# A change to a kernel

A Trainium2 kernel in raw Bass. Each change is traced through the code before it is run; then its result is given, and at the end why.

## The inputs

From the reference program:

~~~python
D_MODEL = 2048
BATCH = 1
SEQ = 256
DEPTH = 1
D_RNN = 2048
RNN_BLOCKS = 16
RNN_BLOCK_W = D_RNN // RNN_BLOCKS
CONV_W = 4
LRU_C = 8.0
HEAD_DIM = 128
HEADS_PER_GROUP = 8
DILATED_GROUPS = ((128, 1), (512, 4), (2048, 16))
N_GROUPS = len(DILATED_GROUPS)
N_ATTN_HEADS = N_GROUPS * HEADS_PER_GROUP
D_QKV = N_ATTN_HEADS * HEAD_DIM
D_ATTN_OUT = HEADS_PER_GROUP * HEAD_DIM
ATTN_BLOCK = 128
ROPE_THETA = 500000.0
ROT_DIM = HEAD_DIM // 4
NORM_EPS = 1e-6
SPLIT_SIZES = (D_RNN, D_RNN, D_QKV, D_QKV, D_QKV, D_ATTN_OUT, D_MODEL, D_MODEL)
D_IN_TOTAL = 2 * D_RNN + 3 * D_QKV + D_ATTN_OUT + 2 * D_MODEL
DEPTH_2 = 2
CHUNK = 64
Q_BLOCK = 128
EPS = 1e-6
N_BRANCH = 3
BRANCH_WIDTH = D_MODEL // 2
A_NOPE = 128
A_ROPE = 64
A_V = 128
A_HEADS = BRANCH_WIDTH // A_V
A_Q_RANK = D_MODEL // 4
A_KV_RANK = D_MODEL // 8
A_ROPE_THETA = 10000.0
B_DK = 64
B_DV = 128
B_HEADS = BRANCH_WIDTH // B_DV
B_ROT = B_DK // 4
B_ROPE_THETA = 500000.0
C_DH = 128
C_LEFT_CHUNKS = 8
def setup_inputs(seed=0):
    out = dict(first_inputs(seed))
    for name, value in second_inputs(seed + 1).items():
        if name != "x":
            out[name + "_2"] = value
    return out
def setup_inputs(seed=0):
    import zlib
    import numpy as np
    out = dict(_drawn_inputs(seed))
    spreads = {}
    factors = {'b_rg': 8.0,
     'b_ig': 8.0,
     'ln_post_g': 3.62,
     'g_pre_2': 6.128,
     'a_g_cq_2': 8.0,
     'a_g_ckv_2': 8.0,
     'a_g_q_2': 8.0,
     'a_g_k_2': 8.0,
     'b_g_q_2': 8.0,
     'b_g_k_2': 8.0,
     'b_lam_2': 3.01,
     'b_g_sub_2': 8.0,
     'c_g_q_2': 8.0,
     'c_g_k_2': 8.0,
     'c_rel_bias_2': 6.784}
    for name, (base, spread) in spreads.items():
        noise = np.random.default_rng([zlib.crc32(name.encode()), seed]).standard_normal(out[name].shape)
        drawn = base * np.exp(spread * noise) if base else spread * noise
        out[name] = jnp.asarray(drawn.astype(out[name].dtype))
    for name, factor in factors.items():
        out[name] = (out[name] * factor).astype(out[name].dtype)
    return out
~~~

## The kernel

This version passes the check below. Parts that the changes do not touch are left out, as marked.

~~~python
from contextlib import ExitStack
import numpy as np
import concourse.bass as bass
from concourse import mybir
F32 = mybir.dt.float32
F32R = mybir.dt.float32r
ALU = mybir.AluOpType
ACT = mybir.ActivationFunctionType
AX = mybir.AxisListType
P = 128
S = 256
D = 2048
NT = D // P
UC = 2048
# ... lines 15 to 17 left out
SM = S + P
# ... lines 19 to 35 left out
ROT_HALF = {"1": 16, "B": 8}
T_C, T_S, T_R, T_M, N_TAB = 0, 256, 512, 640, 640 + 1152
T_RG = T_M + 384
def events(text):
    out = []
    for word in text.split():
        what = word.rstrip("0123456789-")
        first, _, last = word[len(what):].partition("-")
        out += [(what, j) for j in range(int(first or 0), int(last or first or 0) + 1)]
    return out
EVENTS = {
    "1": events("u12-15 s0 u16-17 t0 u18 s1 u19-20 p0 t1 u21 p1 u22-23"),
    "A": events("u0-2 h6 rot norm h7-8 s h9-10 t0-1 h11 p0-1"),
    "B": events("u0-4 norm u5-6 s0 u7-8 t0 s1 u9 p0 h20 t1 h21 p1 h22 n0-1 h23"),
# ... lines 50 to 64 stand in the diff
SIDE = {
    "RX": {4: AGAIN, 10: FIRST | FIFTH, 11: FIRST | FIFTH, 12: FIRST},
    "RG": {4: FIRST, 8: FIRST, 12: FIRST, 16: FIRST, 22: AGAIN, 24: AGAIN},
    "1": {16: FIRST, 18: FIRST, 19: FIRST, 21: FIRST, 22: FIRST},
    "A": {1: FIRST, 3: FIRST | FIFTH, 4: FIFTH, 5: FIFTH},
    "B": {5: FIRST, 7: FIRST, 9: FIRST, 10: FIRST | FIFTH, 11: FIRST | FIFTH},
    "C": {5: FIRST, 7: FIRST, 9: FIRST, 10: FIRST, 11: FIRST},
    "head": [{0: FIRST, 3: FIRST, 8: AGAIN, 12: FIRST, 14: FIRST}, {1: FIFTH, 2: AGAIN, 8: AGAIN, 12: FIRST, 14: FIRST}],
}
MAPS = {"1": 3, "A": 1, "B": 2, "C": 1}
SCALE = {"1": 128 ** -0.5, "A": 192 ** -0.5, "B": 64 ** -0.5, "C": 128 ** -0.5}
UNITS = {"1": 24, "A": 6, "B": 12, "C": 12}
def units(kind):
    return UNITS[kind]
def chunk_of_unit(kind):
    if kind == "A":
        return {0: [0], 2: [1, 2], 3: [3], 5: [4]}
    return {j: [j // 2] for j in range(1, units(kind), 2)}
CHUNKS = {"1": 12, "A": 5, "B": 6, "C": 6}
# ... lines 84 to 89 left out
LU = {"A": 16}
LC = {"A": 8}
LU_BR, LC_BR = {}, {}
for _k, _n in (("A", "B"), ("B", "C"), ("C", None)):
# ... lines 94 to 97 left out
LU_WO, LC_WO = LU_BR["C"] + 8, LC_BR["C"] + 8
LU_N, LC_N = LU_WO + 16, LC_WO + 8
PI = {"A": 0, "B": 1, "C": 2}
# ... lines 101 to 109 left out
class Steps:
    def __init__(self, eng, sem):
        self.eng, self.sem, self.base, self.n = eng, sem, 0, 0
    def done(self, ins):
        ins.then_inc(self.sem, 1)
        self.n += 1
        self.eng.wait_ge(self.sem, self.base + self.n)
# ... lines 117 to 124 left out
def build(nc, xT, w_in, w_gate, w_rnn, w_att, w_o, w_in2, w_uq, w_ukv, w_br, w_out2,
          vec1, vec2, blam, consts, tabs, bias_c, outT):
    ctx = ExitStack()
    with ctx:
        def sb(name, cols, dt=F32):
            return ctx.enter_context(nc.sbuf_tensor(name, [P, cols], dt))
        def sem(name):
            return ctx.enter_context(nc.semaphore(name))
        raw = sb("raw", 2 * UC)
        hl = sb("hl", HL, F32R)
# ... lines 135 to 141 stand in the diff
        corr = sb("corr", 2 * 512)
        cst = sb("cst", 3 * P)
        tab = sb("tab", N_TAB)
# ... lines 145 to 150 stand in the diff
        def part(j, e, h, a=0, n=UC // 2):
            first = j % 2 * SLOT + (LO_AT if e else HI_AT) + h * UC // 2 + a
            return hl[:, first:first + n]
        h3 = hT[:, :].rearrange("p (t n) -> p t n", n=512)
        u3 = uT[:, :].rearrange("p (t n) -> p t n", n=512)
        x3 = xres[:, :].rearrange("p (t n) -> p t n", n=S)
        m3 = mix[:, :].rearrange("p (t n) -> p t n", n=S)
# ... lines 158 to 168 left out
        v_l = w3[:, 24:26, :]
        sums_of_r = {"B": u3[:, 15, P:2 * P], "C": u3[:, 15, 0:P]}
        squares_a = [slice(0, 3), slice(3, 5)]
        sq_parts = [u3[:, 8 + 2 * h:10 + 2 * h, :].rearrange("p a (b n) -> p (a b) n", b=2) for h in range(2)]
# ... lines 173 to 178 left out
        v_1 = w3[:, 18:24, :].rearrange("p (t g) n -> p t g n", t=2)
# ... lines 180 to 187 left out
        raw_landed = [[sem(f"raw_landed{j}{h}") for h in range(2)] for j in range(2)]
        x_landed = [sem(f"x_landed{q}") for q in range(4)]
        vec_landed, cst_landed, tab_landed, rw_landed, lam_landed, out_stored = (
            sem(n) for n in ("vec_landed", "cst_landed", "tab_landed", "rw_landed", "lam_landed", "out_stored"))
        hi_done, lo_done, half_done = sem("hi_done"), sem("lo_done"), sem("half_done")
        corr_copied, evac_done = sem("corr_copied"), sem("evac_done")
        bank_done, bank_copied, bank_stored = sem("bank_done"), sem("bank_copied"), sem("bank_stored")
        act_steps, dve_steps = sem("act_steps"), sem("dve_steps")
        n_sq, n_sum, n_mean, n_rs, n_val, n_hi, h_ready = (
            sem(n) for n in ("n_sq", "n_sum", "n_mean", "n_rs", "n_val", "n_hi", "h_ready"))
        x_ready, n_last, y_scaled, hp_hi, hp_ready = (
            sem(n) for n in ("x_ready", "n_last", "y_scaled", "hp_hi", "hp_ready"))
        x_first, first_landed, first_hi, first_lo = (
            sem(n) for n in ("x_first", "first_landed", "first_hi", "first_lo"))
        rc_tap, rc_conv, rc_mm, rc_sig, rc_a2, rc_e, rc_root, rc_ix, rc_scan, rc_gs, rc_val, rc_hi, ru_ready = (
            sem(n) for n in ("rc_tap", "rc_conv", "rc_mm", "rc_sig", "rc_a2", "rc_e", "rc_root", "rc_ix", "rc_scan",
                             "rc_gs", "rc_val", "rc_hi", "ru_ready"))
        sp_exp, sp_done, sp_y = sem("sp_exp"), sem("sp_done"), sem("sp_y")
        g_sig = sem("g_sig")
        z_sig, sq_hi, sq_ready, ones_ready, norm_done, r_ready, rot_done, qk_ready = (
            sem(n) for n in ("z_sig", "sq_hi", "sq_ready", "ones_ready", "norm_done", "r_ready", "rot_done", "qk_ready"))
# ... lines 209 to 214 stand in the diff
            sem(n) for n in ("a_sq", "a_sum", "a_rs", "a_val", "a_hi", "a_ready", "a_rot", "kr_ready"))
        a_sq_hi = sem("a_sq_hi")
        a_part, rope_r, roped, a_summed = sem("a_part"), sem("rope_r"), sem("roped"), sem("a_summed")
        rope_gain = sem("rope_gain")
        kr_landed = [[sem(f"kr_landed{j}{h}") for h in range(2)] for j in range(2)]
        lam_prod, lam_exp = sem("lam_prod"), sem("lam_exp")
        merged, mix_hi, mix_ready = sem("merged"), sem("mix_hi"), sem("mix_ready")
# ... lines 222 to 230 left out
        rec_dve = schedule("conv0 || conv1 | e0 ix0 | conv2 | b0 scan0 e1 ix1 | conv3 | ix2 | e2 b1 scan1 | "
                           "ix3 b2 scan2 | e3 out0 | b3 scan3 lo0 | out1 | out2 lo1 | out3 lo2 | lo3")
# ... lines 233 to 245 left out
        def score_bank(kind, e):
            return e if kind in "AC" else 0
        def score_cols(kind, e):
            return (sc_1 if kind == "1" else sc_l)[:, SM * score_bank(kind, e):][:, 0:SM * MAPS[kind]]
        def transposed(kind, e):
            if kind == "1":
                return pa3[:, 0:3, 0:SM], pt_1.rearrange("p (m n) -> p m n", m=3)
# ... lines 253 to 258 stand in the diff
            n = 2 * score_bank(kind, e)
            return nmax_[:, n:], lsum_[:, n:], rsum_[:, n:]
        def softmax_parts(kind, e):
            nm = MAPS[kind]
            sc = score_cols(kind, e)
            if kind == "1":
                maps = sc.rearrange("p (m n) -> p m n", m=nm)
                return [maps[:, :, 0:S], maps[:, :, S:SM]]
            return [sc[:, SM * m + a:SM * m + b] for m in range(nm) for a, b in ((0, S), (S, SM))]
        @block.sync
        def _(sp):
            def load(u, j, src, n=UC, apart=None, halves=(0, 1)):
                k, half = src.shape[0] // (2 * P), src.shape[0] // 2
                for h in halves:
                    sp.wait_ge(lo_done, 2 * u + h + 1)
                    a = j % 2 * UC + h * (apart or n // 2)
                    sp.dma_start(raw[:, a:a + n // 2].rearrange("p (k n) -> p k n", k=k),
                                 src[half * h:half * h + half, :].rearrange("(k p) n -> p k n", p=P))\
# ... lines 277 to 340 left out
            for l in range(2):
# ... lines 342 to 345 left out
                for c, col in enumerate(cols):
                    for j in range(2):
                        if c == 3:
                            src = w_in2[bass.ds(l * D + 1024 * j, 1024), bass.ds(col, 64)]
                            dst = raw[:, j * UC:j * UC + UC].rearrange("p (h n) -> p h n", h=2)[:, :, 0:512]\
# ... lines 351 to 397 left out
            for c in range(NCH - 1):
                sp.wait_ge(evac_done, C_L + 2 * LC_N - NCH + c + 3)
# ... lines 400 to 402 left out
            sp.wait_ge(evac_done, C_L + 2 * LC_N + 2)
# ... lines 404 to 406 left out
        def _(pe):
            def mm(out, lhsT, rhs, start, stop):
                return nc.tensor.matmul(out, lhsT, rhs, start=start, stop=stop, skip_group_check=True)
# ... lines 410 to 451 left out
            def opening(u0, c0, tiles_ready, first_parts, weights_parts=None, summed=None):
                for q in range(4):
                    wh, wl = split_view(q % 2, CH)
                    for h in range(2):
                        if weights_parts is None or (q, h) != (0, 0):
                            pe.wait_ge(lo_done, 2 * (u0 + q) + h + 5)
                        if q == 0:
                            pe.wait_ge(evac_done, c0 + h + 1)
# ... lines 460 to 470 left out
            def unit(u, j, c, cj, op, first, last, form="f", subs=2, ready=None, halves=(0, 1), first_parts=None, side=()):
# ... lines 472 to 477 left out
                for h in halves:
                    pe.wait_ge(lo_done, 2 * u + h + 5)
                    if first and h == 0 and c is not None:
                        pe.wait_ge(evac_done, c + 1)
# ... lines 482 to 543 left out
            def recurrence_gates(q):
                pe.wait_ge(rc_conv, q + 1)
                pe.wait_ge(rw_landed, 32 * (q // 2 + 1))
                for k in range(4):
# ... lines 548 to 550 left out
                    for j in range(2):
                        w = xres[:, (8 + 4 * j) * S:(12 + 4 * j) * S]
                        ins = nc.tensor.matmul(pa3[:, k, j * S:j * S + S], w[:, t * P:t * P + P], x3[:, t, :],
                                               start=True, stop=True, skip_group_check=True)
# ... lines 555 to 559 left out
            for c in range(2, NCH):
                for j in range(2):
                    unit(U_RX + 2 * c + j, j, C_RX + c, c, u3 if c < RAW_CHUNKS else h3, j == 0, j == 1,
# ... lines 563 to 569 left out
            product(U_YR, C_YR, u3, lambda q: pe.wait_ge(ru_ready, 1 + q))
            def rotate():
                nc.tensor.matmul(pa3[:, 3, 0:S], tab[:, T_RG:T_RG + P], qk_l[:, 2, :], start=True, stop=True,
                                 skip_group_check=True).then_inc(rot_done, 1)
            def squares_sum(kind, l):
                pe.wait_ge(ones_ready, l + 1)
                if kind == "A":
                    for h in range(2):
                        mm(pa3[:, 2, 0:S], sums_of_r["B"], sq_a[h][:, 2, :], h == 0, h == 1)
                for b in range(2):
                    for h in range(2):
                        part = sq_a[h][:, 3 * b:3 * b + 2, :].rearrange("p t n -> p (t n)") if kind == "A" else \
                            u3[:, 8 + 2 * h + b, :]
                        ins = mm(pa3[:, b, :], sums_of_r["B" if kind == "B" else "C"], part, h == 0, h == 1)
                ins.then_inc(norm_done, 1)
            def scores_with_rope(l, p):
                def piece(e, tq, a, b, start, stop):
                    nk = P if tq == 0 else S
                    out = pa3[:, e, S:S + P] if tq == 0 else pa3[:, e, 0:S]
                    return nc.tensor.matmul(out, a[:, tq * P:tq * P + P], b[:, 0:nk], start=start, stop=stop,
                                            skip_group_check=True)
# ... lines 591 to 601 left out
            def scores(kind, e):
                blocks = [(m, tq) for m in range(MAPS[kind]) for tq in (0, 1)]
                if kind == "B":
                    blocks = [(0, 1), (1, 1), (0, 0), (1, 0)]
                for m, tq in blocks:
# ... lines 607 to 609 left out
                    else:
                        h = slice(64 * m, 64 * m + 64) if kind == "B" else slice(0, P)
                        a, b = qk_l[h, e, q], qk_l[h, 2 + e, 0:nk]
                    out = pa3[:, bank, 0:S] if tq else pa3[:, bank, S:S + P]
                    ins = nc.tensor.matmul(out, a, b, start=True, stop=True, skip_group_check=True)
                ins.then_inc(scores_done, 1)
            def transposes(kind, e):
                sc, (out, _) = score_cols(kind, e), transposed(kind, e)
                for m in range(3 if kind == "1" else 1):
                    for b, col in enumerate((S, 0, P)):
                        ins = nc.tensor.transpose(out[:, m, b * P:b * P + P], sc[:, SM * m + col:SM * m + col + P],
                                                  ident)
                ins.then_inc(tr_done, 1)
# ... lines 623 to 634 stand in the diff
                mm(out, xh, yl, False, False)
                return mm(out, xl, yh, False, stop)
            def queries(b, u):
                wh, wl = apart_view(0, 768)
                for out, a in ((pg3[:, b, 0:S], 0), (pg3[:, b, S:], P), (pg3[:, b + 1, 0:S], 2 * P)):
                    for k in range(4):
                        w = [x[k // 2][:, k % 2 * 384 + a:k % 2 * 384 + a + P] for x in (wh, wl)]
                        ins = three_terms(out, *w, u3[:, 8 + k, 0:S], u3[:, 8 + k, S:], k == 0, k == 3)
                ins.then_inc(half_done, 2)
            def keys_and_values(b, u):
                wh, wl = apart_view(0, 512)
                for e in range(2):
                    for k in range(2):
                        w = [x[k][:, S * e:S * e + P] for x in (wh, wl)]
                        ins = three_terms(pg3[:, b, e * S:e * S + S], *w, u3[:, 12 + k, 0:S], u3[:, 12 + k, S:], k == 0, k == 1)
                ins.then_inc(a_part, 1)
                vh, vl = ([x.rearrange("p (e n) -> p e n", e=2)[:, :, P:S] for x in w] for w in (wh, wl))
                for t in range(2):
                    for k in range(2):
                        xh, xl = (u3[:, 12 + k, a + t * P:a + t * P + P] for a in (0, S))
                        ins = three_terms(pg3[:, b + 1, t * S:t * S + S], xh, xl, vh[k], vl[k], k == 0, k == 1)
                ins.then_inc(half_done, 2)
            def pair(kind, l, p, u, c, bank=0):
                pi = pi_of(kind, l, p)
# ... lines 659 to 662 left out
                for what, j in EVENTS[kind]:
                    if kind == "A" and what in "uh":
                        n, halves = (j, (0, 1)) if what == "u" else (j // 2, (j % 2,))
                        near, far = bank, 2 - bank
                        if n == 0:
                            pe.wait_ge(a_ready, l + 1)
                            pe.wait_ge(lo_done, 2 * u + 6)
                            pe.wait_ge(evac_done, c + 1)
                            queries(near, u)
                        elif n == 2:
                            pe.wait_ge(lo_done, 2 * (u + 2) + 6)
                            pe.wait_ge(evac_done, c + 3)
                            keys_and_values(near, u)
                        else:
                            cc, at = (3, far) if n < 4 else (4, near)
                            if n in (1, 4) and 0 in halves:
                                pe.wait_ge(evac_done, c + (2 if n == 1 else 5))
                            unit(u + n, n, None, at // 2, h3, n in (1, 4), n in (3, 5), halves=halves,
                                 side=SIDE["A"][n])
# ... lines 682 to 687 left out
                    elif what == "norm":
                        pe.wait_ge(sq_ready, pi - 4 + 1)
                        squares_sum(kind, l)
                    elif what == "rot":
                        pe.wait_ge(rope_gain, l + 1)
                        pe.wait_ge(evac_done, c + 3)
                        rotate()
                    elif what == "s" and kind == "A":
                        pe.wait_ge(qk_ready, 6 * PAIRS + pi - PAIRS + 1)
                        scores_with_rope(l, p)
                    elif what == "s":
# ... lines 699 to 712 stand in the diff
                        nc.tensor.matmul(pa3[:, j, 0:S], ones, nt3[:, 2 + 2 * j, :], start=True, stop=True,
                                         skip_group_check=True).then_inc(on_done, 1)
            with pe.Fori(0, PAIRS) as p:
                pair("1", 0, p, U_P1 + p * units("1"), C_P1 + p * CHUNKS["1"])
            half_product(U_YA, C_YA, 2 * PAIRS)
            product(U_WO, C_WO, h3, lambda q: pe.wait_ge(mix_ready, 1 + q), by_bank=True)
            post_sum()
            for l in range(2):
                ul, cl_ = U_L + l * LU_N, C_L + l * LC_N
                for c in range(8):
                    if c == 6:
                        pe.wait_ge(a_summed, l + 1)
                        nc.tensor.matmul(pa3[:, 0, 0:S], ones, m3[:, 6, :], start=True, stop=True)
                        nc.tensor.matmul(pa3[:, 0, S:], ones, m3[:, 10, :], start=True, stop=True, skip_group_check=True)
                        nc.tensor.matmul(pa3[:, 1, 0:S], blk, m3[:, 12, :], start=True, stop=True).then_inc(a_sum, 1)
                    for j in range(2):
                        for halves in ((0,), (1,)):
                            unit(ul + 2 * c + j, j, cl_ + c, c, u3 if c < RAW_HEAD else h3, j == 0, j == 1,
# ... lines 731 to 740 left out
                for kind in "ABC":
                    turns = 2 if kind == "A" else 1
# ... lines 743 to 746 left out
                    half_product(ul + LU_BR[kind], cl_ + LC_BR[kind], 2 * (PAIRS + 12 * l + 4 * PI[kind] + PAIRS),
                                 (FIRST, ()) if kind == "A" else ((), ()))
# ... lines 749 to 751 left out
        def _(act):
            steps = Steps(act, act_steps)
            def hi(u0, j, halves=(0, 1), n=UC // 2):
                landed = 8 * u0 + 16 * (j // 2 + 1)
                for h in halves:
# ... lines 757 to 760 left out
                    nc.scalar.activation(part(j, 0, h, 0, n), raw[:, bass.ds(j % 2 * UC + a, n)], ACT.Copy)\
                        .then_inc(hi_done, 1)
            def copy_corr(u_last, c, cj, n=2, skipped=0, halves=2):
                act.wait_ge(half_done, 2 * u_last + halves)
                act.wait_ge(evac_done, c + 1)
                b = 2 * (cj % 2)
                nc.scalar.activation(cr[:, cj % 2, 0:n, :], pg3[:, b:b + n, S:], ACT.Copy)\
                    .then_inc(corr_copied, 1 + skipped)
            def copy_corr_by_bank(u_last, c, n):
                act.wait_ge(bank_done, n + 1)
                act.wait_ge(evac_done, c + 1)
                nc.scalar.activation(cr[:, 1, 0, :], pg3[:, 2, S:], ACT.Copy).then_inc(bank_copied, 1)
                act.wait_ge(half_done, 2 * u_last + 2)
                nc.scalar.activation(cr[:, 1, 1, :], pg3[:, 3, S:], ACT.Copy).then_inc(corr_copied, 1)
# ... lines 775 to 806 left out
            def split_h(n, src, parts):
                for q in parts:
                    act.wait_ge(n_val, 4 * n + q + 1)
                    nc.scalar.activation(h3[:, quarters[q], 0:S], src[:, quarters[q], :], ACT.Copy).then_inc(n_hi, 1)
# ... lines 811 to 816 left out
            def gate_sigmoid(i, c0, gates):
                act.wait_ge(evac_done, c0 + 2)
                gt = gates[:, bass.ds(4 * i, 4), :]
                nc.scalar.activation(gt, gt, ACT.Sigmoid).then_inc(g_sig, 1)
            def recurrence(step, q):
                r, i, _, mq = rec(q)
                if step == "tap":
                    xc = rec(q)[2]
                    act.wait_ge(evac_done, C_RG + 2)
# ... lines 826 to 860 left out
                elif step == "gs":
                    act.wait_ge(evac_done, C_RG + 2 * q + 2 + 2)
                    act.wait_ge(rc_scan, q // 2 + 2)
                    nc.scalar.activation(rec_gate[q], g3[:, quarters[q], :], ACT.Sigmoid).then_inc(rc_gs, 1)
                elif step == "split":
                    act.wait_ge(rc_val, q + 1)
                    nc.scalar.activation(u3[:, quarters[q], 0:S], mq, ACT.Copy).then_inc(rc_hi, 1)
# ... lines 868 to 876 left out
            for n, tiles in enumerate(RX_TILES):
                act.wait_ge(x_landed[n - 1] if n else x_first, 16)
                gained(u3, x3, v1[:, V_PRE:V_PRE + NT], tiles).then_inc(hp_hi, 1)
                if n == 0:
                    act.wait_ge(first_landed, 16)
                    nc.scalar.activation(part(0, 0, 0, 0, 512), raw[:, 0:512], ACT.Copy).then_inc(first_hi, 1)
                elif n == 1:
                    act.wait_ge(raw_landed[0][0], 16)
                    nc.scalar.activation(part(0, 0, 0, 512, 512), raw[:, 512:1024], ACT.Copy).then_inc(hi_done, 1)
# ... lines 886 to 909 left out
            def exponentials(kind, e, hd):
                nmax, lsum, _ = head_stats(kind, e)
                act.wait_ge(max_ready, hd + 1)
# ... lines 913 to 915 left out
            def split_o(kind, p, e, hd):
                act.wait_ge(o_ready, hd + 1)
                o = (o_1 if kind == "1" else o_l)[e].unsqueeze(1)
                nc.scalar.activation(u3[:, bass.ds(2 * p + e, 1), 0:S], o, ACT.Copy).then_inc(o_hi, 1)
            def z_sigmoid(z, zt, evacuated, times=1):
                act.preload_act_table(ACT.Sigmoid)
                act.wait_ge(evac_done, evacuated)
                nc.scalar.activation(zt, z, ACT.Sigmoid).then_inc(z_sig, times)
                exp_table()
            def pair(kind, l, p, u, c, bank=0):
                pi = pi_of(kind, l, p)
                ends = chunk_of_unit(kind)
                for what, j in ACT_EVENTS[kind]:
                    hd = 2 * pi + j
                    if kind == "A" and what in "uh":
# ... lines 931 to 934 left out
                    elif what == "q":
                        act.wait_ge(evac_done, c + 3 + j)
                        act.wait_ge(u_ready, 2 * pi)
                        t = squares_a[j]
                        steps.done(nc.scalar.activation(nt3[:, t, :], qk_l[:, t, :], ACT.Square))
                        nc.scalar.activation(sq_a[0][:, t, :], nt3[:, t, :], ACT.Copy).then_inc(a_sq_hi, 1)
                    elif what in "uh":
# ... lines 942 to 945 left out
                        if kind in "BC" and j == 3 and what == "u":
                            hi(u, 5, (0,))
                            act.wait_ge(evac_done, c + 2 + 2)
                            act.wait_ge(u_ready, 2 * pi)
                            steps.done(nc.scalar.activation(nt3[:, 0:4, :], qk_l[:, 0:4, :], ACT.Square))
                            nc.scalar.activation(sq_parts[0], nt3[:, 0:4, :], ACT.Copy).then_inc(sq_hi, 1)
# ... lines 952 to 957 left out
                    elif what == "norm":
                        act.wait_ge(norm_done, pi - 4 + 1)
                        if kind == "A":
                            rsqrt(nt3[:, 9, :], pa3[:, 2, 0:S], 1.0 / 64, rope_r)
                        rsqrt(nt3[:, 5:9, :], pa[:, 0:1024].rearrange("p (t n) -> p t n", n=S),
                              1.0 / (64 if kind == "B" else P), r_ready)
                    elif what == "s":
                        exponentials(kind, j, hd)
                    elif what == "t":
                        act.wait_ge(tr_done, hd + 1)
# ... lines 968 to 974 stand in the diff
                    elif what == "p":
                        split_o(kind, p, j, hd)
                    elif what == "n":
                        act.wait_ge(on_done, n_of(l, p) + j + 1)
                        rsqrt(nt3[:, 3 + 2 * j, :], pa3[:, j, 0:S], 1.0 / P, or_ready)
                    elif what == "o":
                        split_o(kind, p, j, hd)
# ... lines 982 to 987 left out
            for c in range(NCH):
                hi(U_WO + 2 * c, 2)
                if c < NCH - 1:
                    copy_corr(U_WO + 2 * c + 1, C_WO + c, c)
                    hi(U_WO + 2 * c, 3)
                    act.wait_ge(evac_done, C_WO + c + 3)
# ... lines 994 to 997 left out
            act.wait_ge(evac_done, C_WO + NCH + 2)
# ... lines 999 to 1001 left out
            for n, tiles in enumerate(FIRST_TILES):
                act.wait_ge(x_ready, n + 1)
                gained(u3, x3, pre, tiles).then_inc(hp_hi, 1)
# ... lines 1005 to 1008 left out
            for l in range(2):
                ul, cl_ = U_L + l * LU_N, C_L + l * LC_N
                for c in range(8):
# ... lines 1012 to 1022 left out
                    if c == 3:
                        act.wait_ge(lam_prod, l + 1)
                        nc.scalar.activation(lam2, lam2, ACT.Exp).then_inc(lam_exp, 1)
                        act.wait_ge(evac_done, cl_ + 4 + 2)
                        nc.scalar.activation(m3[:, 6:12, :], m3[:, 0:6, :], ACT.Square)
                        nc.scalar.activation(m3[:, 12, :], kr, ACT.Square).then_inc(a_sq, 1)
                    if c == 5:
# ... lines 1030 to 1034 left out
                        nc.scalar.activation(u3[:, 8:14, 0:S], m3[:, 6:12, :], ACT.Copy).then_inc(a_hi, 1)
                        nc.scalar.activation(u3[:, 15, 0:S], cst[:, P:3 * P], ACT.Copy).then_inc(ones_ready, 1)
                z_sigmoid(z3[:, 0:8, :], g3[:, 8:16, :], cl_ + LC["A"] + 2, PAIRS)
                for kind in "ABC":
                    turns = 2 if kind == "A" else 1
# ... lines 1040 to 1046 left out
                    half_product(ul + LU_BR[kind], cl_ + LC_BR[kind], G_L + l * G_N + NCH * PI[kind], kind == "C")
# ... lines 1048 to 1051 left out
                for c in range(NCH):
# ... lines 1053 to 1060 left out
                    if l == 0:
                        act.wait_ge(evac_done, co + c + 3)
                        gained(u3, x3, v2[:, W_PRE:W_PRE + NT], tiles_of(c)).then_inc(hp_hi, 1)
        @block.vector
        def _(dve):
            steps = Steps(dve, dve_steps)
            tt, stt = nc.vector.tensor_tensor, nc.vector.scalar_tensor_tensor
            def lo(u0, j, halves=(0, 1), n=UC // 2):
                for h in halves:
                    dve.wait_ge(hi_done, 2 * (u0 + j) + h + 1)
                    a = h * UC // 2
                    tt(part(j, 1, h, 0, n), raw[:, bass.ds(j % 2 * UC + a, n)], part(j, 0, h, 0, n).bitcast(F32),
                       ALU.subtract).then_inc(lo_done, 1)
# ... lines 1074 to 1083 left out
            def store(c, cj, out, n=2):
                join(c, cj, out, n).then_inc(evac_done, 1)
# ... lines 1086 to 1091 left out
            def gated(i, j, c0, gates, gate, first):
                c, tiles, t = c0 + 2 * i + j, bass.ds(4 * i + 2 * j, 2), sums_of(j)
                store(c, j, t)
                dve.wait_ge(evac_done, c + 3)
# ... lines 1096 to 1110 left out
            def mixed_half_product(u0, c0, gates, splits):
                def mix_lo(i):
                    dve.wait_ge(mix_hi, splits + i + 1)
                    tiles = slice(4 * i, 4 * i + 4)
                    tt(h3[:, tiles, S:], m3[:, tiles, :], h3[:, tiles, 0:S].bitcast(F32), ALU.subtract).then_inc(mix_ready, 1)
# ... lines 1116 to 1122 left out
            def chunk_squares(c, x):
                dve.wait_ge(evac_done, c + 3)
# ... lines 1125 to 1140 left out
            def h_lo(h, src, q):
                dve.wait_ge(n_hi, 4 * h + q + 1)
                hq = h3[:, quarters[q], :]
                tt(hq[:, :, S:], src[:, quarters[q], :], hq[:, :, 0:S].bitcast(F32), ALU.subtract).then_inc(h_ready, 1)
# ... lines 1145 to 1165 left out
            def scaled_store(c, cj, out, n=2):
                steps.done(join(c, cj, out, n))
                tt(out, out, over(scale, n), ALU.mult).then_inc(evac_done, 1)
# ... lines 1169 to 1200 left out
            def recurrence(step, q):
# ... lines 1202 to 1224 left out
                else:
                    dve.wait_ge(rc_hi, q + 1)
                    uq = u3[:, quarters[q], :]
                    tt(uq[:, :, S:], mq, uq[:, :, 0:S].bitcast(F32), ALU.subtract).then_inc(ru_ready, 1)
            nc.vector.memset(eps, EPS).then_inc(lo_done, 4)
            nc.vector.memset(lam2, 0.0).then_inc(evac_done, 2)
# ... lines 1231 to 1233 left out
            for n, tiles in enumerate(RX_TILES):
                gained_lo(pre1, tiles, n + 1)
                if n == 0:
                    dve.wait_ge(first_hi, 1)
                    tt(part(0, 1, 0, 0, 512), raw[:, 0:512], part(0, 0, 0, 0, 512).bitcast(F32), ALU.subtract).then_inc(first_lo, 1)
# ... lines 1239 to 1293 left out
            def maxima(kind, e, hd):
                nm = MAPS[kind]
                sc, bank = score_cols(kind, e), score_bank(kind, e)
                dve.wait_ge(scores_done, hd + 1)
                if e and kind in "1B":
                    dve.wait_ge(tr_done, hd)
# ... lines 1300 to 1307 left out
            def probabilities(kind, e, hd):
                parts = softmax_parts(kind, e)
                nmax, lsum, rsum = head_stats(kind, e)
                dve.wait_ge(exp_done, hd + 1)
# ... lines 1312 to 1324 left out
            def target(kind, p, cc):
# ... lines 1326 to 1335 left out
                else:
                    if cc < 4:
                        return (qk_l[:, 0:2, :], qk_l[:, 2:4, :], v_l, z3[:, 0:2, :])[cc]
# ... lines 1339 to 1342 left out
            def squares_lo(n, j):
                t = squares_a[j]
                dve.wait_ge(a_sq_hi, 2 * n + j + 1)
                return tt(sq_a[1][:, t, :], nt3[:, t, :], sq_a[0][:, t, :].bitcast(F32), ALU.subtract)
            def pair(kind, l, p, u, c, bank=0):
                pi = pi_of(kind, l, p)
                ends = chunk_of_unit(kind)
                for what, j in DVE_EVENTS[kind]:
                    hd = 2 * pi + j
                    if kind == "A" and what in "uh":
                        n, halves = (j, (0, 1)) if what == "u" else (j // 2, (j % 2,))
                        both = [pg3[:, b, :].rearrange("p (t n) -> p t n", n=S) for b in (bank, bank + 1)]
                        if n == 0:
                            dve.wait_ge(half_done, 2 * u + 2)
                            nc.vector.tensor_copy(qk_l[:, 0:2, :], both[0])
                            nc.vector.tensor_copy(qk_l[:, 2:3, :], both[1][:, 0:1, :]).then_inc(evac_done, 1)
                        elif n == 2:
                            dve.wait_ge(a_part, 4 * l + p + 1)
                            nc.vector.tensor_copy(qk_l[:, 3:5, :], both[0]).then_inc(evac_done, 1)
                            dve.wait_ge(half_done, 2 * (u + 2) + 2)
                            nc.vector.tensor_copy(v_l, both[1]).then_inc(evac_done, 1)
# ... lines 1364 to 1367 left out
                        lo(u, n + 2, halves, 512 if n == 0 else UC // 2)
                    elif what == "q":
                        squares_lo(4 * l + p, j)
                    elif what in "uh":
# ... lines 1372 to 1375 left out
                        if kind in "BC" and j == 3 and what == "u":
                            lo(u, 5, (0,))
                            dve.wait_ge(sq_hi, pi - 4 * l - 8 + 1)
                            tt(sq_parts[1], nt3[:, 0:4, :], sq_parts[0].bitcast(F32), ALU.subtract).then_inc(sq_ready, 1)
                            halves = (1,)
                        lo(u, n + 2, halves)
# ... lines 1382 to 1385 left out
                    elif what == "norm":
                        gq, gk = {"A": (W_AQN, W_AKN), "B": (W_BQ, W_BK), "C": (W_QC, W_KC)}[kind]
                        if kind == "A":
                            dve.wait_ge(rope_r, 4 * l + p + 1)
                            tt(qk_l[:, 2, :], qk_l[:, 2, :], nt3[:, 9, :], ALU.mult).then_inc(roped, 1)
                        dve.wait_ge(r_ready, pi - 4 + 1)
                        stt(qk_l[:, 0:2, :], qk_l[:, 0:2, :], v2[:, gq:gq + 1], nt3[:, 5:7, :], ALU.mult, ALU.mult)
                        keys = qk_l[:, 3:5, :] if kind == "A" else qk_l[:, 2:4, :]
                        ins = stt(keys, keys, v2[:, gk:gk + 1], nt3[:, 7:9, :], ALU.mult, ALU.mult)
                        if kind == "B":
# ... lines 1396 to 1398 left out
                    elif what == "rot":
                        if kind == "1":
                            dve.wait_ge(tab_landed, 16)
                            dve.wait_ge(evac_done, c + 2 + j + 1)
                            rotate_near(kind, qk_1[0:32, 2 * j:2 * j + 2, :], nt3[0:32, 0:2, :], 2)
                        elif kind == "A":
# ... lines 1405 to 1408 left out
                            steps.done(tt(q, q, turned, ALU.add))
                        else:
                            dve.wait_ge(tab_landed, 16 * (1 + 6 * l + 2))
                            rotate_near(kind, qk_l[:, 0:4, :], nt3[:, 5:9, :], 4)
                    elif what == "s":
                        if kind == "C":
                            dve.wait_ge(tab_landed, 16 * (1 + 6 * l + 3 + p))
# ... lines 1416 to 1421 stand in the diff
                        if kind == "B":
                            dve.wait_ge(or_ready, n_of(l, p) + j + 1)
                            steps.done(stt(o, weighted(kind, j), v2[:, W_BS:W_BS + 1], nt3[:, 3 + 2 * j, :], ALU.mult, ALU.mult))
                            ins = stt(o, o, v2[:, W_1LI:W_1LI + 1], z[:, 0, :], ALU.mult, ALU.mult)
                        else:
                            dve.wait_ge(pv_done, hd + 1)
                            ins = tt(o.unsqueeze(1), weighted(kind, j).unsqueeze(1), z, ALU.mult)
                        ins.then_inc(o_ready, 1)
                    elif what == "lo":
                        dve.wait_ge(o_hi, hd + 1)
                        ut, o = u3[:, bass.ds(2 * p + j, 1), :], (o_1 if kind == "1" else o_l)[j].unsqueeze(1)
                        tt(ut[:, :, S:], o, ut[:, :, 0:S].bitcast(F32), ALU.subtract).then_inc(u_ready, 1)
            PAIR_STEPS = {"1": 17, "A": 7, "B": 14, "C": 5}
            def pairs(kind, l, u0, c0):
                turns = 2 if kind == "A" else 1
# ... lines 1437 to 1446 left out
            for c in range(NCH):
                lo(U_WO + 2 * c, 2)
                y = g3[:, 2 * c:2 * c + 2, :]
                if c < NCH - 1:
# ... lines 1451 to 1453 left out
                    lo(U_WO + 2 * c, 3)
# ... lines 1455 to 1458 left out
            join_bank(last, 1, g3[:, NT - 1, :]).then_inc(evac_done, 1)
            dve.wait_ge(evac_done, last + 3)
            tt(sq_new[:, 1, :], g3[:, NT - 1, :], g3[:, NT - 1, :], ALU.mult).then_inc(n_last, 1)
            lo(U_L, 1, (0,))
# ... lines 1463 to 1490 left out
            lo(U_L, 1, (1,))
# ... lines 1492 to 1502 left out
            for l in range(2):
# ... lines 1504 to 1560 left out
                for c in range(NCH):
# ... lines 1562 to 1567 left out
                    if l == 1 and last:
# ... lines 1569 to 1571 left out
                        tt(xt[:, 1, :], xt[:, 1, :], t[:, 1, :], ALU.add).then_inc(evac_done, 1)
                        continue
                    steps.done(join(co + c, c, t))
                    tt(xt, xt, t, ALU.add).then_inc(evac_done, 1)
# ... lines 1576 to 1615 left out
def kernel(**inputs):
# ... lines 1617 to 1621 left out
    def one(v):
# ... lines 1623 to 1663 left out
~~~

## The check

Each version is built for the chip and then run in the instruction-level simulator with its race detector on. The run must end, and the outputs must be finite and agree with the reference within bounds. A version can fail by a data race, a semaphore race, a deadlock, NaN or inf, wrong values, a read of memory that it has not written, or a refusal by the build. The simulator fills memory that was never written with NaN and refuses most reads of bytes that still belong to an earlier tile.

## Change 1, to the kernel above

~~~diff
--- before.py
+++ after.py
@@ -50,15 +50,16 @@
     "C": events("u0-4 norm u5-6 s0-1 u7-8 t0-1 u9 p0 u10 p1 u11"),
 }
 ACT_EVENTS = EVENTS | {
-    "1": events("u0-11") + EVENTS["1"],
-    "A": events("u0 q0 u1 q1 u2 h6 norm h7-8 s0-1 h9-10 t0-1 h11 p0-1"),
-    "B": events("u0-4 norm u5-6 s0 u7-8 t0 s1 u9 p0 h20 t1 h21 p1 h22 n0-1 h23 o0-1"),
+    "1": events("u0-15 s0 u16-17 t0 u18 v0 s1 u19-20 p0 t1 u21 p1 u22-23"),
+    "A": events("u0 q0 u1 q1 u2 h6 norm v0 h7-8 s0-1 h9-10 t0-1 h11 p0-1"),
+    "B": events("u0-4 norm u5-6 v0 s0 u7-8 t0 s1 u9 p0 h20 t1 h21 p1 h22 n0-1 h23 o0-1"),
+    "C": events("u0-4 norm u5-6 v0 s0-1 u7-8 t0-1 u9 p0 u10 p1 u11"),
 }
 DVE_EVENTS = {
-    "1": events("u0-2 rot0 u3-4 rot1 u5-6 rot2 u7-8 rot3 u9-10 rot4 u11-12 rot5 u13-15 s0 x0 u16-18 s1 x1 u19-20 p0 u21 lo0 p1 u22 lo1 u23"),
-    "A": events("u0 q0 u1-2 h6 rot norm h7-8 s0-1 x0-1 h9-11 p0-1 lo0-1"),
-    "B": events("u0-4 norm rot u5-6 s0 x0 u7-8 s1 x1 u9 h20-22 n0-1 h23 lo0-1"),
-    "C": events("u0-4 norm u5-6 s0-1 x0-1 u7-9 p0 u10 lo0 p1 lo1 u11"),
+    "1": events("u0-2 rot0 u3-4 rot1 u5-6 rot2 u7-8 rot3 u9-10 rot4 u11-12 rot5 u13-15 s0 x0 u16-17 y0 u18 v0 s1 x1 u19-20 p0 y1 u21 lo0 p1 u22 lo1 u23"),
+    "A": events("u0 q0 u1-2 h6 rot norm h7 v0 h8 s0-1 x0-1 h9-10 y0-1 h11 p0-1 lo0-1"),
+    "B": events("u0-4 norm rot u5-6 v0 s0 x0 u7-8 y0 s1 x1 u9 h20 y1 h21-22 n0-1 h23 lo0-1"),
+    "C": events("u0-4 norm u5-6 v0 s0-1 x0-1 u7-8 y0-1 u9 p0 u10 lo0 p1 lo1 u11"),
 }
 RUNS = -1
 FIRST, FIFTH, AGAIN = frozenset((0,)), frozenset((4,)), frozenset((RUNS, 4))
@@ -135,7 +136,8 @@
         hT = sb("hT", NT * 512, F32R)
         uT = sb("uT", NT * 512, F32R)
         xres = sb("xres", NT * S)
-        with nc.sbuf_tensor("mix_r", [P, 10 * S], F32R) as mix_r:
+        with nc.sbuf_tensor("mix_r", [P, 12 * S], F32R) as mix_r:
+            pt_lo_a = [mix_r[:, (10 + e) * S:(11 + e) * S].unsqueeze(1) for e in range(2)]
             sq_a = [mix_r[:, 5 * S * h:5 * S * h + 5 * S].rearrange("p (t n) -> p t n", n=S) for h in range(2)]
         mix = sb("mix", NT * S)
         gat = sb("gat", NT * S)
@@ -145,6 +147,11 @@
         v1 = sb("v1", N_V1)
         v2 = sb("v2", N_V2)
         sm = sb("sm", 200)
+        with nc.sbuf_tensor("work_r", [P, 31 * 256 + 128], F32R) as work_r:
+            vl_1 = work_r[:, 18 * S:21 * S].rearrange("p (g n) -> p g n", g=3)
+            vl_l = work_r[:, 24 * S:25 * S].unsqueeze(1)
+            pt_hi_1 = work_r[:, 27 * 256:27 * 256 + 1152].rearrange("p (m n) -> p m n", m=3)[:, :, 0:S]
+            pt_hi_l = [work_r[:, a:a + S].unsqueeze(1) for a in (27 * 256 + 768, 2 * S)]
         work = sb("work", 31 * 256 + 128)
         pg = ctx.enter_context(nc.psum_tensor("pg", [P, 4 * 512], F32))
         pa = ctx.enter_context(nc.psum_tensor("pa", [P, 4 * 512], F32))
@@ -209,6 +216,7 @@
         scores_done, max_ready, exp_done, probs_ready, tr_done, pt_ready, pv_done = (
             sem(n) for n in ("scores_done", "max_ready", "exp_done", "probs_ready", "tr_done", "pt_ready",
                              "pv_done"))
+        v_hi, v_lo, pt_hi, pt_lo = sem("v_hi"), sem("v_lo"), sem("pt_hi"), sem("pt_lo")
         o_ready, o_hi, u_ready = sem("o_ready"), sem("o_hi"), sem("u_ready")
         osq_ready, on_done, or_ready = sem("osq_ready"), sem("on_done"), sem("or_ready")
         a_sq, a_sum, a_rs, a_val, a_hi, a_ready, a_rot, kr_ready = (
@@ -253,6 +261,18 @@
             if kind == "B" or e == 0:
                 return pa3[:, 2:3, 0:SM], pt_l.unsqueeze(1)
             return pa3[:, 0:1, 0:SM], nt3[:, 2:4, :].rearrange("p t n -> p (t n)")[:, 0:SM].unsqueeze(1)
+        def pt_split(kind, e):
+            if kind == "1":
+                return pt_hi_1, uT[:, 10 * 512:10 * 512 + 768].rearrange("p (m n) -> p m n", m=3)
+            one = kind == "B" or e == 0
+            lo = pt_lo_a[e] if kind == "A" else (u3[:, 12, S:] if one else u3[:, 13, 0:S]).unsqueeze(1)
+            return pt_hi_l[0 if one else 1], lo
+        def v_split(kind):
+            if kind == "1":
+                return uT[:, 8 * 512:8 * 512 + 768].rearrange("p (g n) -> p g n", g=3), vl_1
+            return u3[:, 14 if kind == "A" else 12, 0:S].unsqueeze(1), vl_l
+        def v_first(kind):
+            return v_1[:, 0, :, :] if kind == "1" else v_l[:, 0:1, :]
         def weighted(kind, e):
             return pa3[:, 3 if e == 0 else 1 if kind in "AC" else 2, 0:S]
         def head_stats(kind, e):
@@ -623,12 +643,14 @@
             def weighted_values(kind, e):
                 es = slice(e * P, e * P + P)
                 nm = 3 if kind == "1" else 1
+                out = weighted(kind, e)
+                vh, vl = v_split(kind)
+                ph, pl = pt_split(kind, e)
                 for m in range(nm):
                     pt = transposed(kind, e)[1][:, m, :]
-                    va, vb = (v_1[:, t, m, es] if kind == "1" else v_l[:, t, es] for t in range(2))
-                    nc.tensor.matmul(weighted(kind, e), va, pt[:, 0:S], start=m == 0, stop=False, skip_group_check=True)
-                    ins = nc.tensor.matmul(weighted(kind, e)[:, P:S], vb, pt[:, S:SM], start=False, stop=m == nm - 1,
-                                           skip_group_check=True)
+                    vb = v_1[:, 1, m, es] if kind == "1" else v_l[:, 1, es]
+                    three_terms(out, vh[:, m, es], vl[:, m, es], ph[:, m, :], pl[:, m, :], m == 0, False)
+                    ins = mm(out[:, P:S], vb, pt[:, S:SM], False, m == nm - 1)
                 ins.then_inc(pv_done, 1)
             def three_terms(out, xh, xl, yh, yl, start, stop):
                 mm(out, xh, yh, start, False)
@@ -699,14 +721,19 @@
                         pe.wait_ge(qk_ready, 6 * p + 6 if kind == "1" else 6 * PAIRS + pi - PAIRS + 1)
                         if j and kind == "1":
                             pe.wait_ge(pt_ready, 2 * pi + 1)
+                            pe.wait_ge(pt_lo, 2 * pi + 1)
                         scores(kind, j)
                     elif what == "t":
                         pe.wait_ge(probs_ready, 2 * pi + j + 1)
                         if j and kind == "B":
                             pe.wait_ge(pt_ready, 2 * pi + 1)
+                            pe.wait_ge(pt_lo, 2 * pi + 1)
                         transposes(kind, j)
                     elif what == "p":
+                        if j == 0:
+                            pe.wait_ge(v_lo, pi + 1)
                         pe.wait_ge(pt_ready, 2 * pi + j + 1)
+                        pe.wait_ge(pt_lo, 2 * pi + j + 1)
                         weighted_values(kind, j)
                     elif what == "n":
                         pe.wait_ge(osq_ready, n_of(l, p) + j + 1)
@@ -968,7 +995,11 @@
                         if j and kind in "1B":
                             act.wait_ge(pv_done, 2 * pi + 1)
                         src, dst = transposed(kind, j)
-                        nc.scalar.activation(dst, src, ACT.Copy).then_inc(pt_ready, 1)
+                        nc.scalar.activation(pt_split(kind, j)[0], src[:, :, 0:S], ACT.Copy).then_inc(pt_hi, 1)
+                        nc.scalar.activation(dst[:, :, S:], src[:, :, S:], ACT.Copy).then_inc(pt_ready, 1)
+                    elif what == "v":
+                        act.wait_ge(evac_done, c + (11 if kind == "1" else 5))
+                        nc.scalar.activation(v_split(kind)[0], v_first(kind), ACT.Copy).then_inc(v_hi, 1)
                     elif what == "p" and kind == "B":
                         act.wait_ge(pv_done, hd + 1)
                         nc.scalar.activation(nt3[:, 2 + 2 * j, :], weighted(kind, j), ACT.Square).then_inc(osq_ready, 1)
@@ -1416,6 +1447,14 @@
                         maxima(kind, j, hd)
                     elif what == "x":
                         probabilities(kind, j, hd)
+                    elif what == "y":
+                        high, low = pt_split(kind, j)
+                        dve.wait_ge(pt_hi, hd + 1)
+                        tt(low, transposed(kind, j)[0][:, :, 0:S], high.bitcast(F32), ALU.subtract).then_inc(pt_lo, 1)
+                    elif what == "v":
+                        high, low = v_split(kind)
+                        dve.wait_ge(v_hi, pi + 1)
+                        tt(low, v_first(kind), high.bitcast(F32), ALU.subtract).then_inc(v_lo, 1)
                     elif (what == "p" and kind != "B") or what == "n":
                         z = z3[:, bass.ds(2 * p + j, 1), :] if kind == "A" else z3[:, j:j + 1, :]
                         o = (o_1 if kind == "1" else o_l)[j]
~~~

### Trace

1. The diff, hunk by hunk.
 - Event tables: ACT gains `v0`, DVE gains `v0`, `y0`, `y1`. "C" gets its own ACT list. ACT's "1" list becomes one string, still `u0-15` before `s0`.
 - `mix_r` grows from 10*S to 12*S, and `pt_lo_a` takes tiles 10 and 11.
 - `work_r` is a new F32R alias of `work`, with `vl_1`, `vl_l`, `pt_hi_1`, `pt_hi_l`.
 - Four semaphores are added: `v_hi`, `v_lo`, `pt_hi`, `pt_lo`.
 - `pt_split`, `v_split`, `v_first` select views in `uT`, `mix_r` and `work_r`.
 - `weighted_values` becomes three F32R terms plus one F32 matmul per map.
 - PE gains waits on `pt_lo` and `v_lo`.
 - ACT's "t" becomes two copies (`pt_hi`, then `pt_ready`), and "v" is new.
 - DVE's "y" and "v" subtract to give the low parts.

2. Do the aliases land on the right bytes? `work_r` has 31*256+128 = 8064 columns and is released just before `work` of the same size, the pattern `mix_r` already uses. `v_1` is w3 tiles 18 to 23, so `vl_1` (18*S to 21*S) is exactly `v_1[:, 0]`. `v_l` starts at tile 24, and `vl_l` is its first tile. These are in-place, element for element. `pt_hi_1` is 6912 + 1152 = 8064, the end of the buffer. The definitions of `pt_1`, `pt_l` and `nt3` are left out; 7680 + 384 = 8064 and 2*S are consistent with `pt_l` and `nt3[:, 2]`. No space is added.

3. Are operand shapes legal? Kind "1": low [P,3,256], PSUM source [P,3,256], high [P,3,256] with row step 384. Other kinds: all [P,1,256]. Each `tt` in "y" has one PSUM input and one SBUF input, so the limit of one PSUM input for VectorE holds. The matmuls have `vh[:, m, es]` [P,128] against `ph[:, m, :]` [P,256] into `out` [P,256]. Only the first term at m=0 starts the bank, and the last `mm` covers `out[:, P:S]` as before. `three_terms` is defined later in the same scope but before any call.

4. Does ACT's "v" see landed values? For B, `target` gives chunk 2 as `v_l`; its evacuation raises `evac_done` to c+3+2 = c+5, the wait used. For A the third increment (`v_l, both[1]`) is also c+5. For "1", rot5 uses c+8 for chunk 5, so c+11 means chunks 0 to 8. Three value chunks after six query/key chunks fit; their `target` line is left out.

5. Do the new semaphores count correctly? `v_hi` and `v_lo` rise once per pair, waited at pi+1. `pt_hi` and `pt_lo` rise once per head, waited at hd+1 = 2*pi+j+1. First pair: 1, then 1 and 2. Pair pi=4 (first A): 5, then 9 and 10. Last pair, pi=27: 28, then 55 and 56. `PAIR_STEPS` needs no change, because no added instruction uses `steps.done`.

6. Can the new events deadlock? Kind "1": DVE reaches y0 after u17. ACT does t0 after u17, needing PE's t0, which needs `probs_ready` from x0, earlier on DVE. v0 on ACT needs chunk 8, stored at DVE u17. s1 on PE needs y0, which precedes u18 on DVE. y1 follows p0 on all three engines. B: y1 follows h20, matching ACT's t1 after h20. A: ACT v0 waits for DVE u2, and DVE v0 follows h7, for which ACT has by then only to pass v0 and h7. C: y0-1 matches t0-1 after u8. No cycle.

7. Can low or high buffers be overwritten early? In "1" and B, head 1's `pt_hi` copy waits for `pv_done` 2*pi+1, so y1 follows PE's read of head 0. A and C use separate places per head. `uT` tiles 8 to 11 in "1" lie above the 8 output tiles. A's tile 14 is outside 8:14 and 15. B and C use 12 and 13 beside squares in 8 to 11. A's low parts sit after `sq_a`'s ten tiles. The next pair's `v` follows an evacuation which follows the earlier PE reads.

8. PSUM reuse by PE: s1 in "1" rewrites banks 0 to 2, B's t1 rewrites bank 2, and B's p1 writes bank 2. Each waits for both `pt_ready` and `pt_lo`, so PE is held off both readers.

9. Are the two readers held off each other? ACT issues
 `nc.scalar.activation(pt_split(kind, j)[0], src[:, :, 0:S], ACT.Copy).then_inc(pt_hi, 1)` and directly after it
 `nc.scalar.activation(dst[:, :, S:], src[:, :, S:], ACT.Copy).then_inc(pt_ready, 1)`.
 DVE issues `dve.wait_ge(pt_hi, hd + 1)` and then reads `transposed(kind, j)[0][:, :, 0:S]`. The first copy's completion releases DVE just as the second copy begins. For A's e=0, ACT reads bank 2 columns 256 to 383 while DVE reads bank 2 columns 0 to 255, on all 128 partitions. For "1" it is banks 0 to 2 on both sides.

10. Does any line close that? `pt_ready` is waited only by PE; DVE has no wait on it between `pt_hi` and the subtraction. The Trainium skill's PSUM page states that ScalarE-read with VectorE-read on one bank and quadrant collides even at disjoint columns, with wrong data for the readers. Contrast `copy_corr_by_bank`, which raises a semaphore per bank after its copy. The bytes are disjoint and both accesses are reads, so a check by bytes alone would stay silent; one by bank would stop here. The page settles the chip, not how the check treats two reads.

11. Weighing. Counts, aliases, shapes and order against PE close. The one open place is the pair of reads in step 9, first met at t0/y0 of the first kind "1" pair. The forecast is a PSUM bank conflict, with a pass likely if the check ignores two reads.

Verdict before the run: it fails with a data race (chance of passing: 47 in 100).

### Result

The version failed with a data race.

~~~text
PsumBankConflict: PSUM bank conflict (core 0): DVE READ(pa) and the earlier Activation READ(pa) both use PSUM bank 4, partitions 0-31, and nothing orders them: the earlier instruction is Activation instruction #341 and engine DVE is only synchronized with Activation instructions through #340.
Prior Instruction I-13456 : ACT Activation out=[dt.float32@work_set+7168:[[8064, 128], [384, 3], [1, 128]]] in=[dt.float32@pa_set+256:[[2048, 128], [512, 3], [1, 128]], 0, 1, 0] func=ActivationFunctionType.Copy  update:S[pt_ready]++1
Current Instruction I-17932 : DVE TensorTensor wait:S[pt_hi]>=R[DVE_tmp_17887] out=[dt.float32r@uT_set+5120:[[8192, 128], [1, 768]]] in=[dt.float32@pa_set:[[2048, 128], [512, 3], [1, 256]], dt.float32@work_r_set+6912:[[8064, 128], [384, 3], [1, 256]]] op=AluOpType.subtract  update:S[pt_lo]++1
~~~

## Trying a fix

Steps 9 and 10 found it: Activation #341, the tail copy raising `pt_ready`, reads `pa` from column 256; DVE's `TensorTensor` raising `pt_lo` reads columns 0 to 255, synchronized only through #340, the `pt_hi` copy. Bank 4 is `pa`'s first. A DVE wait on `pt_ready` covers every kind.

~~~diff
--- before.py
+++ after.py
@@ -1451,4 +1451,5 @@
                         high, low = pt_split(kind, j)
                         dve.wait_ge(pt_hi, hd + 1)
+                        dve.wait_ge(pt_ready, hd + 1)
                         tt(low, transposed(kind, j)[0][:, :, 0:S], high.bitcast(F32), ALU.subtract).then_inc(pt_lo, 1)
                     elif what == "v":
~~~

`pt_ready` rises once per head, so `hd + 1` covers this head's tail copy. That copy does not depend on `pt_lo` of its own head, so no cycle appears, and later increments come from the same ACT stream. PE's writes still wait for `pt_lo`. In A and C the next head's copies use another bank. The remaining risk is a hidden second fault: an alias or a value read in left-out lines, which keeps the chance below certainty. Chance of passing: 76 in 100.

The patched version passed the check.

The run confirms that the added wait clears the reported conflict and that no other refusal follows; the patched version was not run on a chip. The patch cures the fault: `y` now starts after both ACT copies of its head. It gives up the overlap of the tail copy with DVE's subtraction. Since `pt_ready` follows `pt_hi` in ACT's order, the kept wait on `pt_hi` is likely redundant, which no run tested.

## Why change 1 failed

By the Trainium skill's PSUM page, ScalarE and VectorE may not touch one bank and quadrant at once, two reads at disjoint columns included. Before the change one ACT copy read the whole block, and DVE had no "y" read, so the pair did not exist. On a chip, overlapping reads would be harmed: the page measured `PSUM_COLLISION` with wrong reader data. This kernel on a chip is not run.

The trace in hindsight. The forecast before the run was right. Steps 9 and 10 decided it, with `pt_ready` "waited only by PE". The result settles the doubt left in steps 10 and 11: the check does refuse two reads of one bank and quadrant by two engines when nothing orders them.

Step 1 is loose about `v_first`: it returns slices of `v_1` or `v_l`, which are views of `w3`, and not of the three buffers that the step names.

Step 6 is false in "y1 follows p0 on all three engines": only DVE has `y1`; in the PE and ACT lists for "1" it is `t1` that follows `p0`.

Step 2's places for `pt_l` and `nt3`, step 4's value chunks for "1", and step 8's score banks rested on left-out lines. Step 7's claim that the next pair's `v` follows the earlier PE reads was asserted without a printed line. The patched version's pass showed no fault there. Steps 3 and 5 recount correctly, including 28, 55 and 56 for the last pair.

To carry over. When a copy out of PSUM is split in two and another engine gets a new read of the same banks, check that the new read is ordered against every one of the copies that touches the same bank and quadrant. A wait on the last of them is one way. Reads of disjoint columns in one bank and quadrant still collide when they overlap in time.
